# A change to a kernel

A Trainium2 kernel in Tile. Each change is traced through the code before it is run; then its result is given, and at the end why.

## The inputs

From the reference program:

~~~python
D_MODEL = 1024
BATCH = 1
SEQ = 1024
DEPTH = 1
DEC_BATCH = 8
DEC_SEQ = 16
PAST_LEN = 1024
CHUNK = 64
HEAD_DIM = 64
N_HEADS = D_MODEL // HEAD_DIM
N_HEADS_SB = N_HEADS // 2
N_HEADS_CB = N_HEADS - N_HEADS_SB
W_SB = N_HEADS_SB * HEAD_DIM
W_CB = N_HEADS_CB * HEAD_DIM
MIX_WIDTH = W_SB + W_CB
BAND_CHUNKS = 8
BAND = BAND_CHUNKS * CHUNK
REL_MAX = 128
D_FF = -(-8 * D_MODEL // (3 * 256)) * 256
PLE_DIM = 256
QBLOCK = 128
EPS = 1e-6
kernel_name = "hymba_stickbreak_chunkband_stream_step"
_drawn_inputs = setup_inputs
def setup_inputs(seed: int = 0) -> dict:
    key = jax.random.key(seed)
    ks = jax.random.split(key, 24)
    n = jax.random.normal
    f = jnp.float32
    lb = min(BAND, PAST_LEN)
    return {
        "x_prompt": n(ks[0], (BATCH, SEQ, D_MODEL), f),
        "x_sample": n(ks[1], (DEC_BATCH, DEC_SEQ, D_MODEL), f),
        "p_prompt": n(ks[2], (DEPTH, BATCH, SEQ, PLE_DIM), f),
        "p_sample": n(ks[3], (DEPTH, DEC_BATCH, DEC_SEQ, PLE_DIM), f),
        "cache_sb_k": n(ks[4], (DEPTH, DEC_BATCH, PAST_LEN, N_HEADS_SB, HEAD_DIM), f),
        "cache_sb_v": n(ks[5], (DEPTH, DEC_BATCH, PAST_LEN, N_HEADS_SB, HEAD_DIM), f),
        "cache_cb_k": n(ks[6], (DEPTH, DEC_BATCH, lb, N_HEADS_CB, HEAD_DIM), f),
        "cache_cb_v": n(ks[7], (DEPTH, DEC_BATCH, lb, N_HEADS_CB, HEAD_DIM), f),
        "g_mix": 1.0 + 0.05 * n(ks[8], (DEPTH, D_MODEL), f),
        "w_in": n(ks[9], (DEPTH, D_MODEL, 3 * MIX_WIDTH), f) * D_MODEL ** -0.5,
        "rel_table": 0.5 * n(ks[10], (DEPTH, 2 * REL_MAX + 1, N_HEADS_CB), f),
        "g_out_sb": 1.0 + 0.05 * n(ks[11], (DEPTH, W_SB), f),
        "g_out_cb": 1.0 + 0.05 * n(ks[12], (DEPTH, W_CB), f),
        "w_out": n(ks[13], (DEPTH, MIX_WIDTH, D_MODEL), f) * MIX_WIDTH ** -0.5,
        "g_ffn": 1.0 + 0.05 * n(ks[14], (DEPTH, D_MODEL), f),
        "w_gate": n(ks[15], (DEPTH, D_MODEL, D_FF), f) * D_MODEL ** -0.5,
        "w_up": n(ks[16], (DEPTH, D_MODEL, D_FF), f) * D_MODEL ** -0.5,
        "w_down": n(ks[17], (DEPTH, D_FF, D_MODEL), f) * D_FF ** -0.5,
        "g_ple": 1.0 + 0.05 * n(ks[18], (DEPTH, D_MODEL), f),
        "w_ple_gate": n(ks[19], (DEPTH, D_MODEL, D_MODEL), f) * D_MODEL ** -0.5,
        "w_ple_proj": n(ks[20], (DEPTH, PLE_DIM, D_MODEL), f) * PLE_DIM ** -0.5,
        "g_final": 1.0 + 0.05 * n(ks[21], (D_MODEL,), f),
    }
def setup_inputs(seed=0):
    import zlib
    import numpy as np
    out = dict(_drawn_inputs(seed))
    spreads = {}
    factors = {'g_ple': 21.545}
    for name, (base, spread) in spreads.items():
        noise = np.random.default_rng([zlib.crc32(name.encode()), seed]).standard_normal(out[name].shape)
        drawn = base * np.exp(spread * noise) if base else spread * noise
        out[name] = __import__('jax').numpy.asarray(drawn.astype(out[name].dtype))
    for name, factor in factors.items():
        out[name] = (out[name] * factor).astype(out[name].dtype)
    return out
~~~

## The kernel

This version passes the check below. Parts that the changes do not touch are left out, as marked.

~~~python
from contextlib import ExitStack
from itertools import zip_longest
import numpy as np
import concourse.bacc as _bacc
import concourse.bass as bass
import concourse.tile as tile
from concourse import mybir
from concourse._compat import with_exitstack
from concourse.bass_utils import run_bass_kernel_spmd as _run
from concourse.masks import make_identity
F32 = mybir.dt.float32
F32R = mybir.dt.float32r
# ... lines 13 to 17 left out
DRAM = bass.MemoryType.DRAM
P = 128
D = 1024
KT = 8
NP = 8
NT = 9
HD = 64
DFF = 2816
EPS = 1e-6
NEG = -1e30
LATE = 2
# ... lines 29 to 36 stand in the diff
    ctx: ExitStack,
    tc: tile.TileContext,
    x_prompt: bass.AP,
    x_sample: bass.AP,
    p_prompt: bass.AP,
    p_sample: bass.AP,
    cache_sb_k: bass.AP,
    cache_sb_v: bass.AP,
    cache_cb_k: bass.AP,
# ... lines 46 to 52 left out
    w_out: bass.AP,
# ... lines 54 to 72 left out
):
    nc = tc.nc
    V, A, G, T = nc.vector, nc.scalar, nc.gpsimd, nc.tensor
    cst = ctx.enter_context(tc.tile_pool(name="cst", bufs=1))
    dram = ctx.enter_context(tc.tile_pool(name="dram", bufs=1, space=DRAM))
    ident = cst.tile([P, P], F32, name="ident")
    make_identity(nc, ident)
    nhalf = cst.tile([P, 16], F32, name="nhalf")
    V.memset(nhalf, -0.5)
    g_out = cst.tile([P, KT], F32, name="g_out")
    zero = cst.tile([P, P], F32, name="zero")
    V.memset(zero, 0.0)
    x_tok = [x_prompt[0, t * P : (t + 1) * P, :] for t in range(NP)] + [x_sample.rearrange("b i d -> (b i) d")]
# ... lines 86 to 90 left out
        T.matmul(out, lhsT=ah, rhs=bh, start=start, stop=False)
        T.matmul(out, lhsT=ah, rhs=bl, start=False, stop=False)
        T.matmul(out, lhsT=al, rhs=bh, start=False, stop=stop)
# ... lines 94 to 108 left out
    def load_row(pool, src, tag):
        t_ = pool.tile([P, D], F32, name="row_" + tag, tag=tag)
        nc.sync.dma_start(t_, src.broadcast_to([P, D]))
        return t_
    class Chunks:
        def __init__(self, pool, pre, width, raws, pairs, raw_width=None):
# ... lines 115 to 117 left out
        def raw(self, src, k, n):
            r = self.pool.tile([P, self.raw_width], F32, name=self.pre + "raw", tag=self.pre + "raw", bufs=self.raws)
            v = r[:, : k * n].rearrange("p (k n) -> p k n", k=k)
            nc.sync.dma_start(v, src)
            return v
        def pair(self, k, n):
            if self.both is None:
                self.both = [self.pool.tile([P, self.pairs, self.width], F32R, name=self.pre + part) for part in ("hi", "lo")]
            self.turn = (self.turn + 1) % self.pairs
            return [t_[:, self.turn, : k * n].rearrange("p (k n) -> p k n", k=k) for t_ in self.both]
        def pairs_of(self, k):
            return [t_.rearrange("p s (k n) -> p s k n", k=k) for t_ in self.both], self.turn
        def parts(self, v, k, n, cuts, eng=None):
            h, l = self.pair(k, n)
            s = k // cuts
            for i in range(cuts):
                o = slice(i * s, (i + 1) * s)
                A.copy(h[:, o], v[:, o])
                sub(eng or G, l[:, o], v[:, o], h[:, o])
            return h, l
        def load(self, src, k, n, cuts=2):
            return self.parts(self.raw(src, k, n), k, n, cuts)
    def cols(w, c, n=256):
        return w[:, c * n : (c + 1) * n].rearrange("(k p) c -> p k c", p=P)
    class Transposed:
        def __init__(self):
            self.t = [[[None, None] for g in range(3)] for n in "hl"]
        def add(self, pool, half, name, gs=range(3)):
            for g in gs:
                for n in range(2):
                    self.t[n][g][half] = pool.tile([P, KT // 2, 384], F32R, name=f"{name}{'hl'[n]}{g}{half}")
        def rows(self, g, k):
            return [self.t[n][g][k // 4][:, k % 4] for n in range(2)]
        def tok(self, t, k):
            g, o = divmod(t, 3)
            return [v[:, o * P : (o + 1) * P] for v in self.rows(g, k)]
        def dst(self, t, half):
            g, o = divmod(t, 3)
            return [self.t[n][g][half][:, :, o * P : (o + 1) * P] for n in range(2)]
    def transposed(pst, h, hT, t):
        for half in range(2):
            dh, dl = hT.dst(t, half)
            pt = pst.tile([P, 512], F32, name="pt", tag="T")
            for j in range(4):
                c = (half * 4 + j) * P
                T.transpose(pt[:, j * P : (j + 1) * P], h[:, c : c + P], ident)
            pv = pt.rearrange("p (k n) -> p k n", k=4)
            A.copy(dh, pv)
            sub(V, dl, pv, dh)
    def normed(pool, x, g_row, t, bufs=2):
        h = pool.tile([P, D], F32, name="hrow", tag="hrow", bufs=bufs)
        ss = pool.tile([P, 1], F32, name="ss", tag="ss")
        A.activation(h, x, AF.Square, accum_out=ss)
        r = rstd_of(pool, ss, 1, 1.0 / D, "n")
        V.scalar_tensor_tensor(h, x, r[:, 0:1], g_row, op0=ALU.mult, op1=ALU.mult)
# ... lines 173 to 179 stand in the diff
    actd = [dram.tile([P, 2, NT * P], F32, name=f"act{i}") for i in range(DFF // 256)]
    actsd = [dram.tile([P, 3, 512], F32, name=f"acts{i}") for i in range(DFF // 256 - 1)]
    mixs = [dram.tile([P, 512], F32, name=f"mixs{i}") for i in range(2)]
    gated = [dram.tile([P, 4, 512], F32, name=f"gated{i}") for i in range(7)]
    kv_prompt = {(0, 1): sb_k_p, (0, 2): sb_v_p, (1, 1): cb_k_p, (1, 2): cb_v_p}
    kv_sample = {(0, 1): sb_k_s, (0, 2): sb_v_s, (1, 1): cb_k_s, (1, 2): cb_v_s}
    def qkv(ch, hT, stg, first, second):
        def parts(n, src, scale=1.0):
            both = stg.tile([P, 2, 384], F32R, name="sq", tag="sq")
            hl = [both[:, x, :n] for x in range(2)]
            if scale == 1.0:
                A.copy(hl[0], src)
                sub(V, hl[1], src, hl[0])
            else:
                A.activation(hl[0], src, AF.Copy, scale=scale)
                V.scalar_tensor_tensor(hl[1], src, scale, hl[0].bitcast(F32), op0=ALU.mult, op1=ALU.subtract)
            return [x.bitcast(F32) for x in hl]
# ... lines 197 to 199 left out
        def queries(grp, c, wts):
            wh, wl = wts
            order = [(pr, g) for pr in range(2) for g in range(3)]
            if (grp, c) == (1, 1):
                order.sort(key=lambda x: x[1])
            for pr, g in order:
                m = slice(pr * P, (pr + 1) * P)
                ps_ = ps["o"].tile([P, 384], F32, name="ps", tag="O")
                for k in range(KT):
                    mm3(ps_, wh[:, k, m], wl[:, k, m], *hT.rows(g, k), k == 0, k == KT - 1)
                transposed_out(grp, 0, c * 2 + pr, g, parts(384, ps_, (1 - 2 * grp) * HD**-0.5))
                yield
        def others(grp, w, c, wts, gs):
            wh, wl = wts
            for g in gs:
                st = stg.tile([P, 3, 256], F32, name="st", tag="st", bufs=2)
                for o in range(3):
                    ps_ = ps["o"].tile([P, 256], F32, name="ps", tag="O")
                    for k in range(KT):
                        mm3(ps_, *hT.tok(g * 3 + o, k), wh[:, k], wl[:, k], k == 0, k == KT - 1)
                    (V.tensor_copy if o % 2 else A.copy)(st[:, o], ps_)
                    yield
                if w == 1:
                    for pr in range(2):
                        pt = ps["t"].tile([P, 384], F32, name="pt", tag="T")
                        for o in range(3):
                            T.transpose(pt[:, o * P : (o + 1) * P], st[:, o, pr * P : (pr + 1) * P], ident)
                        transposed_out(grp, 1, c * 2 + pr, g, parts(384, pt))
                else:
                    for o in range(3):
                        sv = stg.tile([P, 2, 384], F32R, name="sv", tag="sq").rearrange("p a b -> p (a b)")[:, :512]
                        sv = sv.rearrange("p (h x d) -> p h x d", h=4, x=2)
# ... lines 232 to 253 left out
        def load(i, cuts=2):
            if i < len(loads):
                grp, w, c = loads[i]
                ready[loads[i]] = ch.load(cols(w_in[0], (grp * 3 + w) * 2 + c), KT, 256, cuts)
        ready[loads[0]] = first
        for i, (grp, w, c) in enumerate(loads):
# ... lines 260 to 262 left out
            if i == 0:
                for n, _ in enumerate(others(grp, w, c, wts, range(3))):
                    if n == 6:
                        ready[loads[1]] = ch.parts(second, KT, 256, 2)
                    yield
                continue
            load(i + 1)
            if w == 0:
                yield from queries(grp, c, wts)
            elif (grp, w) != (0, 2):
                yield from others(grp, w, c, wts, range(3))
            elif c == 0:
                yield from others(0, 2, 0, wts, (2,))
                yield from others(0, 2, 1, ready[0, 2, 1], (2, 0, 1))
                ch.turn = 1 - ch.turn
                load(i + 2)
                yield from others(0, 2, 0, wts, (0, 1))
    def decode(grp, ch, dk):
        nkc = (4, 2)[grp]
        ks = [("k", n, c) for n in range(8) for c in range(nkc)]
        vs = [None] * (nkc + VLAG[grp]) + [("v", n, c) for n in range(8) for c in range(nkc)]
        seq = [x for pieces in zip_longest(ks, vs) for x in pieces if x]
        raws, split = {}, {}
        def fetch(i):
            kind, n, c = seq[i]
            src = ((cache_sb_k, cache_cb_k) if kind == "k" else (cache_sb_v, cache_cb_v))[grp]
            src = src[0, n, c * 256 : (c + 1) * 256]
            raws[i] = ch.raw(src.rearrange("(n p) h d -> p n (h d)", p=P), 2, 512)
        ahead = ch.raws - 1
        for i in range(ahead):
            fetch(i)
        odd = dk.tile([P, 2], F32, name="odd")
        nc.sync.dma_start(odd, consts[:, 0:2])
        if grp == 0:
            own_place = dk.tile([P, 16], F32, name="own_place")
            nc.sync.dma_start(own_place, consts[:, 2:18])
        else:
            bias = dk.tile([P, 528], F32, name="bias")
            nc.sync.dma_start(bias, rel_new)
            A.activation(bias, bias, AF.Copy, scale=-1.0)
# ... lines 303 to 318 stand in the diff
        for t_ in qbd:
            G.memset(t_, 0.0)
        batch = [{"b": b} for b in range(8)]
        def prepare(i):
            kind, n, c = seq[i]
            st, raw = batch[n], raws.pop(i)
            b = st["b"]
            last = c == nkc - 1
            if kind == "v":
                first = [st["wn"]] if c == 0 else []
                split[i] = raw, flip(first + [st["w"][:, n * P : (n + 1) * P] for n in (2 * c, 2 * c + 1)])
                return
            if c == 0:
                q = st["q"] = qbd[n % 2]
                for half in range(2):
                    s = slice(half * 64, half * 64 + 64)
                    A.copy(q[s, :, half * 16 : half * 16 + 16], new_q[s, :, b * 16 : b * 16 + 16])
                st["w"] = dk.tile([P, nkc * 256 + 16], F32, name="wdec", tag="w", bufs=3)
                if grp == 0:
                    st["keep"] = dk.tile([P, nkc * 256 + 16], F32, name="keep", tag="keep", bufs=2)
                st["mx"] = None
            kT = dk.tile([P, 4, 272], F32, name="kT", tag="kT", bufs=AHEAD + 1)
            for m in range(2):
                pt = ps["t"].tile([P, 512], F32, name="pt", tag="T")
                for pr in range(4):
                    T.transpose(pt[:, pr * P : (pr + 1) * P], raw[:, m, pr * P : (pr + 1) * P], ident)
                (A.copy, V.tensor_copy)[m](kT[:, :, m * P : (m + 1) * P], pt.rearrange("p (k n) -> p k n", k=4))
# ... lines 346 to 348 left out
        def flip(srcs):
            pt = ps["d"].tile([P, 512], F32, name="pt", tag="T")
            for i, src in enumerate(srcs):
                T.transpose(pt[:, i * P : (i + 1) * P], src, ident)
            wt = dk.tile([P, 3, P], F32, name="wt", tag="wt", bufs=3)[:, : len(srcs)]
            A.copy(wt, pt[:, : len(srcs) * P].rearrange("p (n m) -> p n m", m=P))
            return wt
        def scores(st, c, kT, _):
            last = c == nkc - 1
            nk = 272 if last else 256
            own = slice(c * 256, c * 256 + nk)
            q, w = st["q"], st["w"][:, own]
            sc = ps["s"].tile([P, 512], F32, name="sdec", tag="S")[:, :nk]
            for pr in range(4):
                T.matmul(sc[pr * 32 : pr * 32 + 32], lhsT=q[:, pr], rhs=kT[:, pr, :nk], start=True, stop=True)
            if grp == 0:
                A.activation(w, sc, AF.Sigmoid)
                A.activation(st["keep"][:, own], sc, AF.Sigmoid, scale=-1.0)
# ... lines 367 to 371 left out
        def weights(st):
            n_old = nkc * 256
            n_all = n_old + 16
            if grp == 0:
                w, keep = st["w"], st["keep"]
# ... lines 377 to 392 left out
        def outputs(st, c, v, wt):
            blocks = [v[:, n] for n in range(2)]
            if c == 0:
                st["acc"] = ps["a"].tile([P, 2, HD], F32, name="acc", tag="A")
                blocks = [new_v] + blocks
            acc = st["acc"].rearrange("p a d -> p (a d)")
            for i, x in enumerate(blocks):
                for pr in range(4):
                    T.matmul(acc[pr * 32 : pr * 32 + 32], lhsT=wt[:, i, pr * 32 : pr * 32 + 32],
                             rhs=x[:, pr * P : (pr + 1) * P], start=(c == 0 and i == 0),
                             stop=(c == nkc - 1 and i == len(blocks) - 1))
        def finish(st):
            b, acc = st["b"], st["acc"]
            own = odd
            if st["rs"] is not None:
                own = dk.tile([P, 2], F32, name="own", tag="own", bufs=2)
                V.tensor_scalar(own, odd, st["rs"], None, op0=ALU.mult)
            ss = dk.tile([P, 1], F32, name="ssd", tag="ssd", bufs=2)
            on = dk.tile([P, 64], F32, name="on", tag="on", bufs=2)
            ow = dk.tile([P, 64], F32, name="ow", tag="ow", bufs=2)
            V.tensor_scalar(on, acc[:, 0], own[:, 0:1], None, op0=ALU.mult)
            V.scalar_tensor_tensor(on, acc[:, 1], own[:, 1:2], on, op0=ALU.mult, op1=ALU.add)
            A.activation(ow, on, AF.Square, accum_out=ss)
            r = rstd_of(dk, ss, 1, 1.0 / HD, "d")
            V.tensor_scalar(ow, on, r[:, 0:1], None, op0=ALU.mult)
            nc.sync.dma_start(mixs[grp][b * 16 : b * 16 + 16, :].rearrange("i (h d) -> h i d", h=8), ow)
        steps, at = [], 0
        for pieces in zip_longest(ks, vs):
            n = sum(x is not None for x in pieces)
            steps.append(range(at, at + n))
            at += n
        yield
        for i in steps[0]:
            prepare(i)
        for j, step in enumerate(steps):
            for i in step:
                if i + ahead < len(seq):
                    fetch(i + ahead)
            for i in steps[j + 1] if j + 1 < len(steps) else ():
                prepare(i)
            for i in step:
                kind, n, c = seq[i]
                (scores if kind == "k" else outputs)(batch[n], c, *split.pop(i))
            for i in step:
                kind, n, c = seq[i]
# ... lines 438 to 444 stand in the diff
            st = {"pr": pr, "grp": grp}
            if grp:
                st["rs"] = ap_.tile([P, 2, NP], F32, name="rsum", tag="rsum", bufs=2)
            return st
        def head(st, hh):
            grp, pr = st["grp"], st["pr"]
            hs = slice(hh * 64, hh * 64 + 64)
            (qh, ql), (kh, kl) = [[qkT[grp][w][x][pr] for x in range(2)] for w in range(2)]
            qk = ap_.tile([P, 3 * D], F32R, name="qk", tag="qk", bufs=2)
            for j, parts in enumerate(((qh, ql), (kh, kh), (kl, kl))):
                for i in range(2):
                    nc.sync.dma_start(qk[i * 64 : i * 64 + 64, j * D : (j + 1) * D].bitcast(F32), parts[i][hs, :D])
            st[hh] = dict(zip(("qq", "kkh", "kkl"), (qk[:, j * D : (j + 1) * D] for j in range(3))))
            if st["grp"] and (pr or hh or "early" in ps):
                bias(st, hh)
        def values(st, hh):
            grp, pr = st["grp"], st["pr"]
            vk = ap_.tile([P, D], F32R, name="vk", tag="vk", bufs=2)
            hc = ((pr % 2) * 2 + hh) * P
            nc.sync.dma_start(
                vk.bitcast(F32).rearrange("p (t n) -> p t n", t=NP),
                vhl[grp][pr // 2, : NP * P, hc : hc + P].rearrange("(t p) n -> p t n", p=P),
            )
# ... lines 468 to 474 stand in the diff
            if st["pr"] or hh:
                G.tensor_scalar(toep, toep, -1.0, None, op0=ALU.mult)
            else:
                A.activation(toep, toep, AF.Copy, scale=-1.0)
            G.memset(toep[0:64, 576:640], -NEG)
            G.memset(toep[64:128, 0:64], -NEG)
            st[hh]["toep"] = toep
        def scores(st, hh, t):
            grp, hd = st["grp"], st[hh]
            if grp and "toep" not in hd:
# ... lines 485 to 487 left out
            w = ap_.tile([P, (t + 1) * P], F32, name="w", tag=f"wa{t}")[:, :n]
            if not grp:
                keep = ap_.tile([P, (7, 8, 6)[t % 3] * P], F32, name="keep", tag=f"keep{t % 3}")[:, :n]
# ... lines 491 to 493 left out
            for lo, hi in ((0, cut), (cut, n)):
                if lo == hi:
                    break
                sc = ps["s"].tile([P, 512], F32, name="S", tag="S")[:, : hi - lo]
                kc = slice(kb0 * P + lo, kb0 * P + hi)
                T.matmul(sc, lhsT=hd["qq"][:, qs], rhs=hd["kkh"][:, kc], start=True, stop=False)
                T.matmul(sc, lhsT=hd["qq"][:, qs], rhs=hd["kkl"][:, kc], start=False, stop=True)
                if not grp:
                    A.activation(w[:, lo:hi], sc, AF.Sigmoid)
                    A.activation(keep[:, lo:hi], sc, AF.Sigmoid, scale=-1.0)
                else:
                    m = ap_.tile([P, 1], F32, name="mxp", tag="mxp", bufs=6)
                    V.tensor_tensor_reduce(w[:, lo:hi], sc, hd["toep"][:, 640 - n + lo : 640 - n + hi], 1.0,
                                           3e38 if mx is None else mx, ALU.add, ALU.min, accum_out=m)
                    mx = m
            if not grp:
                between(keep, ident)
                G.memset(w[:, n - 1 :], 0.0)
                kept.append(G.tensor_tensor(w[:, : n - 1], w[:, : n - 1], keep[:, 1:], op=ALU.mult))
            else:
                A.activation(w, w, AF.Exp, bias=mx, scale=-1.0, accum_out=st["rs"][:, hh, t : t + 1])
            return w
        def flip(st, hh, t, w):
# ... lines 517 to 519 left out
            base = max(0, 2 * g - 4) if grp else 0
            if t % 2 == 0:
                st["wt"] = [ap_.tile([P, 6 + g % 2 * 2, 256], F32R, name=f"wt{n}", tag=f"wta{n}{g % 2}") for n in "hl"]
            wth, wtl = st["wt"]
            nb = t + 1 - kb0
            for c0 in range(0, nb, 4):
                c1 = min(c0 + 4, nb)
                pt = ps["t"].tile([P, 512], F32, name="pt", tag="T")
                for c in range(c0, c1):
                    T.transpose(pt[:, (c - c0) * P : (c - c0 + 1) * P], w[:, c * P : (c + 1) * P], ident)
                pv = pt[:, : (c1 - c0) * P].rearrange("p (k n) -> p k n", n=P)
                ks = slice(kb0 + c0 - base, kb0 + c1 - base)
                qs = slice((t % 2) * P, (t % 2) * P + P)
                A.copy(wth[:, ks, qs], pv)
                sub(V, wtl[:, ks, qs], pv, wth[:, ks, qs])
            return st["wt"]
        def outputs(st, hh, g, wt):
            wth, wtl = wt
            grp = st["grp"]
            base = max(0, 2 * g - 4) if grp else 0
            nkb = 2 * g + 2 - base
            po = ps["t"].tile([P, 512], F32, name="po", tag="T")
            order = [2 * g] + [kb for kb in range(base, 2 * g + 2) if kb != 2 * g]
            for i, kb in enumerate(order):
                c0, c1 = 0, 256
                if kb == 2 * g + 1:
                    c0 = P
                if grp and kb == 2 * g - 4:
                    c1 = P
# ... lines 549 to 561 stand in the diff
                pt = ps["t"].tile([P, 512], F32, name="pt", tag="T")
                for t in range(4):
                    T.transpose(pt[:, t * P : (t + 1) * P], st["ob"][:, (g * 4 + t) * P : (g * 4 + t + 1) * P], ident)
                V.tensor_reduce(own[:, g * 4 : g * 4 + 4], pt.rearrange("p (t x d) -> p t d x", t=4, x=2), axis=AX.X,
                                op=ALU.add)
            sq = st["ob"][:, : NP * HD].rearrange("p (t d) -> p t d", t=NP)
            A.activation(sq, own, AF.Square)
            V.tensor_reduce(st["ss"][:, hh], sq, axis=AX.X, op=ALU.add)
        def finish(st, hh):
            p8, osb = st["grp"] * 4 + st["pr"], st["osb"]
            ss = st["ss"][:, hh]
            if st["grp"]:
                rs = st["rs"][:, hh]
                V.reciprocal(rs, rs)
                V.tensor_tensor(ss, ss, rs, op=ALU.mult)
                V.tensor_tensor(ss, ss, rs, op=ALU.mult)
                r = rstd_of(ap_, ss, NP, 1.0 / HD, "o")
                G.tensor_tensor(r, r, rs, op=ALU.mult)
            else:
# ... lines 581 to 587 stand in the diff
        def run(p8s):
            units = [(pr, hh, t) for pr in p8s for hh in range(2) for t in range(NP)]
            ws, wts = {}, {}
            for i in range(len(units) + lag + 4):
                if i < len(units):
                    pr, hh, t = units[i]
                    if t == 4:
                        values(st[pr], hh)
# ... lines 596 to 606 left out
                if 0 <= j < len(units):
                    pr, hh, t = units[j]
                    wts[j] = flip(st[pr], hh, t, ws.pop(j))
                k = j - 2
                if 0 <= k < len(units):
                    pr, hh, t = units[k]
                    wt = wts.pop(k)
# ... lines 614 to 616 left out
                if 0 <= m < len(units) and units[m][2] == NP - 1:
                    turn(st[units[m][0]], units[m][1])
                    finish(st[units[m][0]], units[m][1])
                yield
        st, done = {0: prepare(0)}, []
        head(st[0], 0)
        return run, st, done
    left, right = ExitStack(), ExitStack()
    ps = {}
    def pool(stack, name, side, bufs=1):
        return stack.enter_context(tc.tile_pool(name=name, bufs=bufs, side=side, reuse_waits="tile"))
    def banks(stack, side, **n):
        for k, m in n.items():
            ps[k] = stack.enter_context(
                tc.tile_pool(name=f"ps_{k}_{len(pool_names)}", bufs=m, space=PSUM, side=side, reuse_waits="tile")
            )
            pool_names.append(k)
    pool_names = []
    def advance(main, side, ratio, steps=None):
# ... lines 636 to 645 left out
    ch = Chunks(pool(ctx, "w1", "left"), "w", 2048, 1, 2)
# ... lines 647 to 651 left out
    hT = Transposed()
    for g in range(3):
        for half in range(2):
            hT.add(hp, half, "hT", (g,))
    all_engines = {getattr(mybir.EngineType, e) for e in ("PE", "Activation", "DVE", "Pool", "SP")}
    with tc.tile_pool(name="x1", bufs=2, side="right") as xp, tc.manual_schedule(engines=all_engines):
        xs = []
        for t in range(NT):
            xs.append(xp.tile([P, D], F32, name="x", tag="x", bufs=NT))
            nc.sync.dma_start(xs[t], x_tok[t])
            if t == 0:
                g1 = xp.tile([1, D], F32, name="g1", bufs=1)
                nc.sync.dma_start(g1, g_mix[0:1, :])
                w0 = ch.pool.tile([P, KT, 256], F32, name="wraw", tag="wraw", bufs=1)
# ... lines 666 to 669 left out
        g_row = ps["g"].tile([P, D], F32, name="g_row")
        for o in (0, 512):
            T.matmul(g_row[:, o : o + 512], lhsT=ones, rhs=g1[:, o : o + 512], start=True, stop=True)
        def row(t):
            return normed(xp, xs[t], g_row, t, 4)
        rows = [row(0)]
        w_first = ch.pair(KT, 256)
# ... lines 677 to 680 left out
        transposed(ps["t"], rows.pop(0), hT, 0)
        rows += [row(1), row(2)]
        project = qkv(ch, hT, stg, w_first, ch.raw(cols(w_in[0], 3), KT, 256))
        next(project)
        transposed(ps["t"], rows.pop(0), hT, 1)
        for t in range(2, NT):
            if t + 1 < NT:
                rows.append(row(t + 1))
            transposed(ps["t"], rows.pop(0), hT, t)
            next(project)
    start.close()
    banks(first, "left", t=2, s=1)
    advance(project, None, 0, 36 - (NT - 1))
    for i, g in enumerate((g_out_sb, g_out_cb)):
        nc.sync.dma_start(g_out[:, i * 4 : i * 4 + 4], g.rearrange("o (k p) -> p (o k)", p=P))
    dstack = ExitStack()
    banks(dstack, "right", d=2, a=1)
    dp = pool(first, "dA", "left")
    dec = decode(0, Chunks(dp, "d", 1024, RAWS, 2), dp)
    with tc.manual_schedule(engines={mybir.EngineType.PE}):
        advance(project, dec, R2, 30)
        for _ in dec:
            pass
    first.close()
    dstack.close()
    banks(left, "left", s=2, t=4)
    at = pool(left, "at", "left")
    run, pairs, done = attention(at, ps, LAG)
    att = run(range(8))
# ... lines 710 to 718 stand in the diff
        def turned(t):
            pn = pp.tile([P, 256], F32, name="pn", tag="pn")
            nc.sync.dma_start(pn, p_tok[t])
            pt = ps["t"].tile([P, 512], F32, name="pt", tag="T")
            for j in range(2):
                T.transpose(pt[:, j * P : (j + 1) * P], pn[:, j * P : (j + 1) * P], ident)
            pT = [pp.tile([P, 2, P], F32R, name=f"pT{n}", tag=f"pT{n}", bufs=PT) for n in "hl"]
            pv = pt[:, :256].rearrange("p (k n) -> p k n", k=2)
# ... lines 727 to 732 stand in the diff
            pT = nxt
            for c in range(2):
                cs = slice(c * 512, c * 512 + 512)
                ps_ = ps["s"].tile([P, 512], F32, name="pj", tag="S")
                for k in range(2):
                    mm3(ps_, pT[0][:, k], pT[1][:, k], wj[0][:, k, cs], wj[1][:, k, cs], k == 0, k == 1)
# ... lines 739 to 744 stand in the diff
    def chain(*parts):
        for p_ in parts:
            yield from p_
    def along(a, b, ratio, due):
        for _ in a:
            yield
            due += ratio
            while due >= 1.0:
                due -= 1.0
                if next(b, "end") != "end":
                    yield
        yield from b
    next(dec)
    advance(att, dec, 0, 3)
    beside = along(dec, embed(), 1.2, -3.0)
    advance(att, beside, 1.0, 40)
# ... lines 761 to 852 stand in the diff
    fstack, xstack = ExitStack(), ExitStack()
    fp = pool(fstack, "forms", "left")
    xg = pool(xstack, "xg", "left")
    ps_o = ctx.enter_context(tc.tile_pool(name="p3o", bufs=4, space=PSUM, reuse_waits="tile"))
    ps_t = ctx.enter_context(tc.tile_pool(name="p3t", bufs=4, space=PSUM, reuse_waits="tile"))
    def bank(n=512):
        return ps_o.tile([P, 512], F32, name="ps", tag="O")[:, :n]
    def tbank(n=512):
        return ps_t.tile([P, 512], F32, name="pt", tag="T")[:, :n]
# ... lines 862 to 866 left out
    def gate_up(i):
        return ch.raw(cols((w_gate, w_up)[i % 2][0], i // 2), KT, 256)
    def gate_up_parts(v, eng=None):
        return ch.parts(v, KT, 256, 4, eng)
    def part_of(w, v, half, eng):
        for i in (0, 2):
            o = slice(half * 4 + i, half * 4 + i + 2)
            A.copy(w[0][:, o], v[:, o])
            sub(eng, w[1][:, o], v[:, o], w[0][:, o])
    raw = gate_up(0)
    def four(v):
        return v.rearrange("p (k n) -> p k n", k=4)
    def fetch(t, half):
        x = xg.tile([P, 512], F32, name="x" + "ab"[half], tag="x" + "ab"[half], bufs=(4, 2)[half])
        nc.sync.dma_start(x, resid[t * P : (t + 1) * P, half * 512 : half * 512 + 512])
        xs[t, half] = x
    def lower(t, half):
        acc = bank()
        for k in range(4):
            mm3(acc, *hT.tok(t, 4 + k), w_b[half][0][:, k], w_b[half][1][:, k], k == 0, k == 3)
        x = xs[t, half]
        V.tensor_tensor(x, x, acc, op=ALU.add)
        nc.sync.dma_start(x1d[t * P : (t + 1) * P, half * 512 : half * 512 + 512], x)
    def squares_of(t, i, x):
        if not i:
            sums_of[t] = xg.tile([P, 2], F32, name="ss", tag="ss", bufs=2)
        junk = (h8[0][:, 0:4] if t == NP else T4[0][:, :, (t % 4) * P : (t % 4 + 1) * P])
        A.activation(junk, four(x), AF.Square, accum_out=sums_of[t][:, i : i + 1])
    def weighed(t):
        x = xs[t, 0]
        squares_of(t, 0, x)
        G.tensor_tensor(x, x, g_row[:, :512], op=ALU.mult)
    def normed_halves(t):
        x = [xs.pop((t, half)) for half in range(2)]
# ... lines 901 to 906 left out
        V.tensor_scalar(r, r, EPS, None, op0=ALU.add)
# ... lines 908 to 912 left out
    def spread(t, h):
        pt = [four(tbank()) for _ in range(2)]
# ... lines 915 to 918 left out
        if t < 4 or t == NP:
            dst = [[v[:, i * 4 : i * 4 + 4] for v in h8] for i in range(2)] if t == NP else [
# ... lines 921 to 929 left out
        if t < NP - 1:
            A.copy(B22[0][:, :, s], q1)
        V.tensor_tensor(t1, v, p0, op=ALU.subtract)
        V.tensor_tensor(q0, q1, v, op=ALU.subtract)
        V.tensor_tensor(v, q1, t1, op=ALU.subtract)
        if t == NP - 1:
# ... lines 936 to 938 left out
            V.tensor_tensor(p1, p1, v, op=ALU.subtract)
# ... lines 940 to 946 left out
        V.tensor_tensor(p1, p1, v, op=ALU.subtract)
# ... lines 948 to 951 left out
    def product(out, a, b, more=False):
        for k in range(4):
            for n, (x, y) in enumerate(((0, 0), (0, 1), (1, 0))):
                T.matmul(out, lhsT=a[x][:, k], rhs=b[y][:, k], start=(not more and k == 0 and n == 0),
# ... lines 956 to 958 left out
    def decoded(w, e, ks=range(KT)):
        for k in ks:
# ... lines 961 to 968 left out
    def sums(v):
        (a11, a12), (a21, a22) = [[v[:, k * 4 : k * 4 + 4, f * P : (f + 1) * P] for k in range(2)] for f in range(2)]
        s1, s2, s3, s4 = [p4.tile([P, 4, P], F32, name=f"s{i}", tag=f"s{i}", bufs=1) for i in (1, 2, 3, 4)]
        V.tensor_tensor(s1, a21, a22, op=ALU.add)
        V.tensor_tensor(s2, s1, a11, op=ALU.subtract)
        V.tensor_tensor(s3, a11, a21, op=ALU.subtract)
        V.tensor_tensor(s4, a12, s2, op=ALU.subtract)
        return s1, s2, s3, s4
    def sum_parts(i, v, eng=G):
        out = [p4.tile([P, 4, P], F32R, name=f"S{i}{n}", tag=f"S{i}{n}", bufs=1) for n in "hl"]
# ... lines 979 to 985 stand in the diff
        for i in range(NT + SKEW):
            if i == SKEW:
                planned.enter_context(tc.manual_schedule(engines={mybir.EngineType.PE}))
            j = i - SKEW
            if i + 1 < NT:
                fetch(order[i + 1], 0)
            if 0 <= j + 1 < NT:
                fetch(order[j + 1], 1)
            if i < NT:
                lower(order[i], 0)
# ... lines 996 to 999 left out
            weighed(order[j])
            lower(order[j], 1)
            if j == NT - 1:
                planned.enter_context(tc.manual_schedule(engines={mybir.EngineType.PE, mybir.EngineType.Activation, mybir.EngineType.DVE}))
            if j == NT - 2:
                w = ch.pair(KT, 256)
                part_of(w, raw, 0, V)
            if rows:
                spread(*rows.pop())
            if j == NT - 1:
                e = decoded(w, bank(256), range(4))
            rows.append((order[j], normed_halves(order[j])))
        part_of(w, raw, 1, G)
        hstack[1].close()
        p4 = pool(hstack[0], "ph4", "right", 2)
        s = sums(raw)
        S = {1: sum_parts(1, s, V)}
        a, u2 = first(w)
        spread(*rows.pop())
# ... lines 1019 to 1022 left out
    with tc.tile_pool(name="ph4b", bufs=2, side="right", reuse_waits="tile") as p4b:
        def halved(out, src, other):
            if other is not None:
                V.tensor_tensor(out, other, src, op=ALU.mult)
                return
            t_ = p4b.tile([P, 512], F32, name="tmp", tag="tmp")
            A.activation(t_, src, AF.Sigmoid)
            V.tensor_tensor(out, t_, src, op=ALU.mult)
# ... lines 1031 to 1033 left out
        for i in range(n_chunk):
# ... lines 1035 to 1043 left out
            elif up:
                wts, place = ch.pairs_of(KT)
                both = tbank().rearrange("p (s n) -> p s n", s=2)
# ... lines 1047 to 1049 left out
            if more and i:
                raw = gate_up(i + 1)
# ... lines 1052 to 1062 left out
            if not i:
                raw = gate_up(1)
# ... lines 1065 to 1075 left out
            def done(f, n, src):
# ... lines 1077 to 1096 left out
            if up:
                su = p4b.tile([P, 3, 512], F32, name="su", tag="su", bufs=1)
                def turned(sg=sg, dec8=dec8, su=su, cf=i // 2):
                    pt = tbank(256)
# ... lines 1101 to 1121 left out
        def fetch_down(d, f, keep=None):
            src = w_down[0, d * 512 : (d + 1) * 512, :].rearrange("(x f p) c -> f p x c", x=2, f=2)[f]
# ... lines 1124 to 1133 left out
        def raws(d):
# ... lines 1135 to 1146 left out
    def put(pair, i, src, eng=G):
# ... lines 1148 to 1192 left out
        V.tensor_tensor(o, o, src, op=ALU.add)
# ... lines 1194 to 1198 left out
    got = next(now)
# ... lines 1200 to 1233 left out
    for d in range(nd):
        if d:
            ahead = raws(d + 1) if d + 1 < nd else None
        if ahead is None:
# ... lines 1238 to 1240 left out
            for f in range(2):
                a_last.append(sB.tile([P, 2, NT * P], F32, name="actr", tag="actr", bufs=4)[:, 0])
                nc.sync.dma_start(a_last[f], actd[2 * nd][:, f])
        A2, W21, A1, W11, d8 = got
        got = next(now)
# ... lines 1246 to 1259 left out
        got = next(now)
# ... lines 1261 to 1272 left out
        got = next(now)
# ... lines 1274 to 1283 left out
        if ahead is not None:
            now = forms(ahead)
            got = next(now)
# ... lines 1287 to 1304 left out
        for half in range(2):
# ... lines 1306 to 1324 left out
        for half in range(2):
# ... lines 1326 to 1338 left out
        V.tensor_scalar(r, r, EPS, None, op0=ALU.add)
# ... lines 1340 to 1349 left out
    def turned_tile(h):
        pt = [four(tbank()) for _ in range(2)]
# ... lines 1352 to 1380 left out
        V.tensor_tensor(s1, v, q1, op=ALU.add)
        V.tensor_tensor(s2, s1, p0, op=ALU.subtract)
        V.tensor_tensor(v, p0, v, op=ALU.subtract)
        V.tensor_tensor(s4, p1, s2, op=ALU.subtract)
# ... lines 1385 to 1449 left out
        V.tensor_tensor(u, u, b, op=ALU.add)
# ... lines 1451 to 1453 left out
        V.tensor_tensor(u3, u, c, op=ALU.add)
# ... lines 1455 to 1465 left out
        V.tensor_tensor(u3, u3, d, op=ALU.add)
# ... lines 1467 to 1470 left out
        V.tensor_tensor(u4, u, c, op=ALU.add)
# ... lines 1472 to 1474 left out
        V.tensor_tensor(u, u, d, op=ALU.add)
# ... lines 1476 to 1483 left out
        for j, (half, f) in enumerate(terms):
# ... lines 1485 to 1531 left out
~~~

## The check

Each version is built for the chip and then run in the instruction-level simulator with its race detector on. The run must end, and the outputs must be finite and agree with the reference within bounds. A version can fail by a data race, a semaphore race, a deadlock, NaN or inf, wrong values, a read of memory that it has not written, or a refusal by the build. The simulator fills memory that was never written with NaN and refuses most reads of bytes that still belong to an earlier tile. Tile gives a tile its slot at its first write; tiles of one tag take their slots in the order in which the code first writes them, while other ready work may be reordered; a deadlock over slots is found when the kernel is built.

## Change 1, to the kernel above

~~~diff
--- before.py
+++ after.py
@@ -29,8 +29,7 @@
 SKEW = 2
 R2 = 1.2
 LAG, RAWS, PT = 5, 7, 2
-HELD = 4
-ORDER = [0, 4, 1, 5, 2, 6, 8, 3, 7]
+FIRST = 2
 VLAG, AHEAD = (2, 1), 2
 @with_exitstack
 def tile_hymba_step(
@@ -173,7 +172,7 @@
         return h
     qkT = [[[dram.tile([4, P, NT * P], F32, name=f"{nm}T{g}{n}") for n in "hl"] for nm in "qk"] for g in range(2)]
     vhl = [dram.tile([2, NT * P, 512], F32, name=f"v{g}") for g in range(2)]
-    mixp = [dram.tile([P, NP, P], F32, name=f"mixp{i}") for i in range(5)]
+    mixp = [dram.tile([P, NP, P], F32, name=f"mixp{i}") for i in range(4)]
     proj = dram.tile([NT * P, D], F32, name="proj")
     resid = dram.tile([NT * P, D], F32, name="resid")
     x1d = dram.tile([NT * P, D], F32, name="x1d")
@@ -303,16 +302,19 @@
         parts = {}
         for what in "qk":
             for x in range(2):
-                t_ = dk.tile([P, 4, P], F32, name=f"s{what}{x}", tag="slo" if x else f"s{what}", bufs=1)
+                if x and grp:
+                    t_ = ps["early"].tile([P, 512], F32, name=f"s{what}{x}", tag="pjo", bufs=2)
+                    t_ = t_.rearrange("p (c n) -> p c n", c=4)
+                else:
+                    t_ = dk.tile([P, 4, P], F32, name=f"s{what}{x}", tag="slo" if x else f"s{what}", bufs=1)
                 nc.sync.dma_start(t_, qkT[grp]["qk".index(what)][x][:, :, NP * P :].rearrange("c p n -> p c n"))
                 parts.setdefault(what, []).append(t_)
             G.tensor_tensor(parts[what][0], parts[what][0], parts[what][1], op=ALU.add)
         new_q, new_k = parts["q"][0], parts["k"][0]
-        sv = dk.tile([P, 2, 4, 2, HD], F32R, name="sv")
-        nc.sync.dma_start(sv.bitcast(F32).rearrange("p c h x d -> p c (h x d)"),
-                          vhl[grp][:, NP * P :, :].rearrange("c p n -> p c n"))
+        both = dk.tile([P, 2 * 512], F32, name="draw", tag="draw", bufs=ch.raws) if grp else dk.tile([P, 1024], F32, name="sv")
+        nc.sync.dma_start(both.rearrange("p (c n) -> p c n", c=2), vhl[grp][:, NP * P :, :].rearrange("c p n -> p c n"))
         new_v = dk.tile([P, 2, 4, HD], F32, name="nv")
-        both = sv.bitcast(F32)
+        both = both.rearrange("p (c h x d) -> p c h x d", c=2, h=4, x=2)
         G.tensor_tensor(new_v, both[:, :, :, 0, :], both[:, :, :, 1, :], op=ALU.add)
         new_v = new_v.rearrange("p c h d -> p (c h d)")
         qbd = [dk.tile([P, 4, 32], F32, name=f"qbd{i}") for i in range(2)]
@@ -438,7 +440,7 @@
                 if c == nkc - 1:
                     (weights if kind == "k" else finish)(batch[n])
             yield
-    kept, last_out = [], []
+    kept = []
     def attention(ap_, ps, lag):
         def prepare(p8):
             grp, pr = divmod(p8, 4)
@@ -468,7 +470,7 @@
             st[hh]["v"] = vk.rearrange("p (t x d) -> p t x d", t=NP, x=2)
         def bias(st, hh):
             if st["pr"] or hh:
-                toep = ap_.tile([P, (8 - hh * 2) * P], F32, name="toep", tag=f"keep{1 + hh}")[:, :640]
+                toep = ap_.tile([P, (7 - hh) * P], F32, name="toep", tag=f"keep{2 * hh}")[:, :640]
             else:
                 toep = ps["early"].tile([P, 640], F32, name="toep", tag="toep", bufs=1)
             nc.sync.dma_start(toep, rel[st["pr"] * 2 + hh])
@@ -549,13 +551,16 @@
                 vs = st[hh]["v"][:, kb].rearrange("p a d -> p (a d)")
                 dst = po[:, c0:c1]
                 T.matmul(dst, lhsT=vs, rhs=wth[:, kb - base, c0:c1], start=(i == 0), stop=False)
-                last_out[:] = [T.matmul(dst, lhsT=vs, rhs=wtl[:, kb - base, c0:c1], start=False, stop=(i == nkb - 1))]
+                T.matmul(dst, lhsT=vs, rhs=wtl[:, kb - base, c0:c1], start=False, stop=(i == nkb - 1))
             if g == 0:
                 st["ob"] = ap_.tile([P, D], F32, name="ob", tag="ob", bufs=1)
             A.copy(st["ob"][:, g * 256 : g * 256 + 256], po[:, :256])
         def turn(st, hh):
             if hh == 0:
-                st["osb"] = ap_.tile([P, NP, P], F32, name="osb", tag="osb", bufs=1)
+                if st["grp"] and st["pr"] % 2:
+                    st["osb"] = ap_.tile([P, NP * P], F32, name="osb", tag="keep1").rearrange("p (t n) -> p t n", t=NP)
+                else:
+                    st["osb"] = ap_.tile([P, NP, P], F32, name="osb", tag="osb", bufs=1)
                 st["ss"] = ap_.tile([P, 2, NP], F32, name="sso", tag="sso", bufs=2)
             own = st["osb"][:, :, hh * HD : (hh + 1) * HD]
             for g in range(2):
@@ -581,7 +586,7 @@
                 r = rstd_of(ap_, ss, NP, 1.0 / HD, "o")
             own = osb[:, :, hh * HD : (hh + 1) * HD]
             (V if p8 + hh == 8 else G).tensor_tensor(own, own, r.unsqueeze(2).broadcast_to([P, NP, HD]), op=ALU.mult)
-            if hh and p8 < 5:
+            if hh and p8 < 4:
                 nc.sync.dma_start(mixp[p8], osb)
             if hh:
                 done.append(p8)
@@ -710,9 +715,37 @@
     advance(project, att, 1.95)
     right.close()
     banks(dstack, "right", d=1, a=1)
+    hT = Transposed()
+    hT.add(pool(left, "hg", "left"), 0, "hU", (0,))
     dp = pool(dstack, "dB", "right")
     dec = decode(1, Chunks(dp, "d", 1024, RAWS - 1, 2), dp)
     pp = ps["early"] = pool(dstack, "pp", "right", 2)
+    def turn_mix(k, g, srcs, pt):
+        for o, src in enumerate(srcs):
+            T.transpose(pt[:, o * P : (o + 1) * P], src, ident)
+        h, l = hT.rows(g, k)
+        gk = g_out[:, k : k + 1]
+        A.activation(h, pt, AF.Copy, scale=gk)
+        V.scalar_tensor_tensor(l, pt, gk, h.bitcast(F32), op0=ALU.mult, op1=ALU.subtract)
+    def out_raw(grp, c):
+        return ch.raw(w_out[0, grp * 512 : grp * 512 + 512, c * 512 : (c + 1) * 512].rearrange("(k p) c -> p k c", p=P),
+                      4, 512)
+    half_weights = []
+    def first_turns():
+        r = ch.pool.tile([P, 2048], F32, name="wraw", tag="wraw", bufs=1)
+        r = r[:, : 4 * 384].rearrange("p (k t n) -> p k t n", k=4, t=3)
+        for k in range(4):
+            nc.sync.dma_start(r[:, k], mixp[k][:, :3])
+        yield
+        yield
+        for k in range(4):
+            pt = ps["t"].tile([P, 512], F32, name="pt", tag="T")[:, :384]
+            turn_mix(k, 0, [r[:, k, o] for o in range(3)], pt)
+            yield
+        half_weights.append(ch.parts(out_raw(0, 0), 4, 512, 2))
+        yield
+        yield
+        half_weights.append(out_raw(0, 1))
     def embed():
         with tc.issue_after(kept[-1].ins):
             wj = ch.load(w_ple_proj[0].rearrange("(k p) c -> p k c", p=P), 2, D)
@@ -727,6 +760,7 @@
             A.copy(pT[0], pv)
             sub(V, pT[1], pv, pT[0])
             return pT
+        beginning = first_turns()
         nxt = turned(0)
         yield
         for t in range(NT):
@@ -739,6 +773,8 @@
                 o = pp.tile([P, 512], F32, name="pjo", tag="pjo", bufs=2)
                 A.copy(o, ps_)
                 nc.sync.dma_start(proj[t * P : (t + 1) * P, cs], o)
+                if t * 2 + c >= FIRST:
+                    next(beginning, None)
                 if c == 0 and t + 1 < NT:
                     nxt = turned(t + 1)
                 yield
@@ -761,92 +797,70 @@
     for _ in beside:
         pass
     dstack.close()
-    hT = Transposed()
     hstack = [ExitStack(), ExitStack()]
-    for half in (1, 0):
-        hT.add(pool(hstack[half], f"h3{half}", "right"), half, "hU")
+    hT.add(pool(hstack[1], "h31", "right"), 1, "hU")
+    hT.add(pool(hstack[0], "h30", "right"), 0, "hU", (1, 2))
     mp = pool(dstack, "mp", "right", 2)
     banks(dstack, "right", m=2)
-    own = [at.tile([P, 7 * P], F32, name="mixs0", tag="keep0")[:, :512], mp.tile([P, 512], F32, name="mixs1", bufs=1)]
-    nc.sync.dma_start(own[0], mixs[0])
-    def sources(k, g, src):
-        return [src[:, o] for o in range(min(3, NP - g * 3))] + [own[k // 4][:, k % 4 * P : k % 4 * P + P]] * (g == 2)
+    own = mp.tile([P, 512], F32, name="mixs1", bufs=1)
     def fetch_mix(k, g):
         n = min(3, NP - g * 3)
         m = mp.tile([P, 3, P], F32, name="mixn", tag="mixn", bufs=3)
         nc.sync.dma_start(m[:, :n], mixp[k][:, g * 3 : g * 3 + n])
-        return sources(k, g, m)
-    def turn_mix(k, g, srcs):
-        pt = ps["m"].tile([P, 384], F32, name="pt", tag="M")
-        for o, src in enumerate(srcs):
-            T.transpose(pt[:, o * P : (o + 1) * P], src, ident)
-        h, l = hT.rows(g, k)
-        gk = g_out[:, k : k + 1]
-        turned_mix[:] = [A.activation(h, pt, AF.Copy, scale=gk)]
-        V.scalar_tensor_tensor(l, pt, gk, h.bitcast(F32), op0=ALU.mult, op1=ALU.subtract)
-    def mix(ks):
-        got = []
-        for k in ks:
-            for g in range(3):
-                got.append((k, g, fetch_mix(k, g)))
-                if len(got) > 2:
-                    turn_mix(*got.pop(0))
-                yield
-        for x in got:
-            turn_mix(*x)
-            yield
+        if n < 3:
+            nc.sync.dma_start(m[:, 2], mixs[0][:, k * P : (k + 1) * P])
+        return [m[:, o] for o in range(3)]
+    def mbank(n):
+        return ps["m"].tile([P, 512], F32, name="acc", tag="M")[:, :n]
     def direct(k):
         for g in range(3):
-            turn_mix(k, g, sources(k, g, pairs[k]["osb"][:, g * 3 : min(g * 3 + 3, NP)]))
+            n = min(3, NP - g * 3)
+            srcs = [pairs[k]["osb"][:, g * 3 + o] for o in range(n)] + [own[:, (k - 4) * P : (k - 3) * P]] * (3 - n)
+            turn_mix(k, g, srcs, mbank(384))
             yield
     def half_tile(t, c, wh, wl):
         cs = slice(c * 512, (c + 1) * 512)
         xs = mp.tile([P, 512], F32, name="xs", tag="xs", bufs=3)
         nc.sync.dma_start(xs, x_tok[t][:, cs])
-        acc = ps["m"].tile([P, 512], F32, name="acc", tag="M")
+        acc = mbank(512)
         for k in range(4):
             mm3(acc, *hT.tok(t, k), wh[:, k], wl[:, k], k == 0, k == 3)
         V.tensor_tensor(xs, xs, acc, op=ALU.add)
         nc.sync.dma_start(resid[t * P : (t + 1) * P, cs], xs)
     def half_out():
-        yield from mix(range(5))
-        for c in range(2):
-            wh, wl = out_weights(0, c)
-            if c:
-                held.append((wh, wl))
-            for t in ORDER if c == 0 else ORDER[:-HELD]:
-                half_tile(t, c, wh, wl)
-                yield
-    def first_done(rest):
-        for _ in range(3):
-            next(rest)
+        turns = [(k, g) for g in (1, 2) for k in range(4)]
+        got = [fetch_mix(*x) for x in turns[:3]]
+        for t in range(NT):
+            half_tile(t, 0, *half_weights[0])
             yield
-        nc.sync.dma_start(own[1], mixs[1])
-        for k in (5, 6):
+            for _ in range(2):
+                if turns:
+                    turn_mix(*turns.pop(0), got.pop(0), mbank(384))
+                    if len(turns) > 2:
+                        got.append(fetch_mix(*turns[2]))
+                    yield
+        w = ch.parts(half_weights[1], 4, 512, 2)
+        for t in range(NT):
+            half_tile(t, 1, *w)
+            yield
+    def as_done(rest):
+        yield next(rest)
+        nc.sync.dma_start(own, mixs[1])
+        for k in (4, 5, 6):
             while k not in done:
-                next(rest, None)
-                yield
+                yield next(rest, None)
+            yield next(rest, None)
             yield from direct(k)
         yield from rest
-    def out_raw(grp, c):
-        return ch.raw(w_out[0, grp * 512 : grp * 512 + 512, c * 512 : (c + 1) * 512].rearrange("(k p) c -> p k c", p=P),
-                      4, 512)
-    def out_weights(grp, c):
-        return ch.parts(out_raw(grp, c), 4, 512, 2)
-    held, turned_mix = [], []
-    side = first_done(half_out())
+    side = as_done(half_out())
     advance(att, side, 1.0)
     for _ in side:
         pass
-    with tc.issue_after(last_out[0].ins):
-        for t in ORDER[-HELD:]:
-            half_tile(t, 1, *held[0])
     for _ in direct(7):
         pass
-    w_b = [out_weights(1, 0)]
-    w_b1 = out_raw(1, 1)
-    with tc.issue_after(turned_mix[0].ins):
-        w_b.append(ch.parts(w_b1, 4, 512, 2, V))
+    def out_weights(grp, c):
+        return ch.parts(out_raw(grp, c), 4, 512, 2)
+    w_b = [out_weights(1, c) for c in range(2)]
     left.close()
     dstack.close()
     hstack[0].close()
@@ -979,7 +993,7 @@
         marks[:] = A.copy(out[0], v[i]), sub(eng, out[1], v[i], out[0])
         return out
     marks = []
-    order = ORDER
+    order = [0, 4, 1, 5, 2, 6, 8, 3, 7]
     xs, sums_of, first_half, rows = {}, {}, {}, []
     fetch(order[0], 0)
     with ExitStack() as planned:
~~~

### Trace

1. Hunks in the diff's order.
 - Constants: `HELD` and `ORDER` go, `FIRST = 2` comes.
 - `mixp`: five DRAM tiles become four.
 - `decode`: for group 1, `sq1`/`sk1` move to `ps["early"]` tag `pjo`, and the value tile `both` moves to tag `draw`.
 - `last_out` goes.
 - `bias`: `toep` moves to tags `keep0`/`keep2`.
 - `turn`: `osb` of odd group-1 pairs moves to tag `keep1`.
 - `finish`: stores to `mixp` only for `p8 < 4`.
 - New pool `hg` holds half 0, group 0 of the new `hT`. `turn_mix`, `out_raw` and `first_turns` are defined earlier.
 - `embed` steps `beginning` once `t * 2 + c >= FIRST`.
 - Tail: `half_out`, `as_done`, `direct`, `mbank` are rewritten; `order` is a literal.

2. Does `ps["early"]` exist when `decode(1, ...)` asks for it? `decode` is a generator, so its body starts at `next(dec)`, after `pp = ps["early"] = pool(...)`. Both users of `pjo` are `[P, 512]` F32, `bufs=2`. `sq1` and `sk1` are each read by one `G.tensor_tensor` in SBUF, then released before `embed` needs the tag. Group 0 takes the `else` branch.

3. The `draw` tag for `both`. `ch.raws` is `RAWS - 1 = 6`, `ahead = 5`. Five raws plus `both` fill six slots. `fetch(5)` needs one freed: `prepare(0)` is emitted first and its transposes free raw 0; the add into `new_v` frees `both`. Bytes: 2·512·4 = 4096, the view `c h x d` = 2·4·2·64 = 1024 elements. No slot cycle appears.

4. `keep` tags. Sizes are 7P, 8P, 6P. `toep` asks `(7 - hh) * P`: 7P in `keep0`, 6P = 768 in `keep2`, and 640 fits both. `osb` asks 8P in `keep1`. Group 1 makes no `keep` tiles. Pair 5's `osb` is reused by pair 7, pair 4's by pair 6; `direct(4)` and `direct(5)` supply the last reads.

5. Will those direct turns be emitted in time? With 128 units and `lag + 4` extra trips, pair 6's first `turn` falls near trip 112 and pair 7's near 128. `as_done` starts after roughly 101 attention steps and reaches `direct(4)` on its third step and `direct(5)` a few later, near trip 110. The slots turn over in code order.

6. `half_out`. `turns` are (1,0..3),(2,0..3); three fetches fill `mixn`. After t=0: (1,0),(1,1). After t=1: (1,2),(1,3). After t=2: (2,0),(2,1). After t=3: (2,2),(2,3). Tile t=3 reads group 1, ready; t=6 reads group 2, ready. Each pop appends `fetch_mix(*turns[2])` while more than two remain, so `got` keeps step. For group 2, n=2 and the third block comes from `mixs[0]`, 128 columns. `direct` adds one block of `own` for g=2, loaded beforehand from `mixs[1]`.

7. Weight pairs. `wj` takes one of the two pair slots, `half_weights[0]` the other, the second half then takes `wj`'s slot after `embed`, and `out_weights(1, 0)` the first again. `first_turns` takes nine calls to end; indices 2..17 give sixteen. `wraw` is single: mix rows, raw (0,0), raw (0,1), each converted or turned before the next is written.

8. PSUM: `s=2, t=4` plus `d, a` or `m=2` is eight banks. `turn_mix` reads one PSUM tensor input on VectorE, which the Trainium skill's PSUM page allows. SBUF: `hg` adds 2·4·384·4 = 12288 bytes beside decode, with 6144 saved by `slo` and `sv`; the total cannot be formed. `left.close()` ends `hg` after the last half-0 read; `lower` reads half 1 only.

9. Who writes `mixp[0..3]` before `first_turns` reads them? Formerly all reads came after the decode phase. Now `nc.sync.dma_start(r[:, k], mixp[k][:, :3])` for k=3 is emitted in the fourth step of `embed` (t=1, c=0, index 2). Tile makes dependencies from what was emitted earlier, so the store must have been emitted first. The counts matter.

10. Steps of `project`: keys 4·9, queries 4·6, values 18+18, total 96 as far as the printed yields show. 8 + 28 = 36 are used first (9+9+6+6+3+3, agreeing with group 2 of the values being complete), then 30. Remaining: 30, at ratio 1.95, gives about 58 attention steps. `advance(att, dec, 0, 3)` makes 61.

11. `along(dec, embed(), 1.2, -3.0)`: four decode steps, first `embed` step at 5, decode 6, `embed` second at 7, decode 8 (the sum is just under 1.0), `embed` third at 9, fourth at 10. At ratio 1.0 the attention has then made about 71 steps, trips 0..70.

12. Pair 3's last unit is 63. `j` trails by lag 5, `k = j - 2`, and the tail of the loop, `lag + 4`, suits `m = j - 4`: `finish` at trip 72, the seventy-third step. Even `m = j - 3` gives trip 71. The line setting `m` and the body of `advance` are left out, so a step or two is uncertain. On the printed numbers the store `mixp[3]` is emitted after the read, and nothing closes this: `first_turns` never looks at `done`, unlike `as_done`.

13. Weighing. Slots, shapes, banks and weight turns hold. The exposed place is the read of `mixp[3]` at `FIRST = 2`, which the count places one or two attention steps before its store; that would be a read of DRAM never written. The margin is small and rests partly on unprinted lines; the space of `hg` is a lesser doubt. The forecast is an unwritten read, held with moderate confidence.

Verdict before the run: it reads memory that it has not written, or goes out of bounds (chance of passing: 45 in 100).

### Result

The version produced NaN or inf.

~~~text
NonfiniteError: mixp3_83 has 49152 nan elements, 100%
~~~

## Trying a fix

Step 12 found this fault. `mixp3_83` is `mixp[3]`, and 49152 is 128·3·128, exactly the slice `mixp[3][:, :3]` that `first_turns` loads. `FIRST` alone starts that load before `finish` emits the store; the repair must await pair 3 in `done`.

~~~diff
--- before.py
+++ after.py
@@ -774,5 +774,5 @@
                 A.copy(o, ps_)
                 nc.sync.dma_start(proj[t * P : (t + 1) * P, cs], o)
-                if t * 2 + c >= FIRST:
+                if t * 2 + c >= FIRST and 3 in done:
                     next(beginning, None)
                 if c == 0 and t + 1 < NT:
~~~

`finish` appends 3 to `done` only after emitting the store to `mixp[3]`, so all four loads now follow their stores. By the count the gate opens near index 3 or 4; `first_turns` needs nine calls and can start as late as index 9. Both half weights should therefore be ready. The main remaining risk is a second fault in the rewritten tail, which the NaN stop may have hidden. Chance of passing: 85 in 100.

The patched version passed the check.

The pass confirms that ordering the loads behind pair 3's store removes the NaN; the patched version was not run on a chip. The gate cures the fault and gives up only the earliest start. "Must await pair 3 in `done`" is too strong, since a larger `FIRST` could also delay the load. The forecast's "index 3 or 4" rests partly on left-out lines. If the gate opened after index 9, `half_weights` would stay incomplete; draining `beginning` after the loop would mend that.

## Why change 1 failed

The deciding rule is Tile's: dependencies come from what has been traced so far. A store traced after a read can only be ordered behind it, and cannot supply its data.

Before the change, position alone protected these reads: `mix` ran inside `half_out`, which started only after `beside` was drained, long after pair 3 had finished.

A chip would be harmed too (not run): the DMA would move whatever DRAM held, and wrong rows would enter `hT`.

The trace in hindsight. The forecast named the right fault, an unwritten read, though the run reported it under NaN or inf. Steps 9 to 12 decided it and hold in their conclusion.

Step 12 rested on left-out lines, for `m` and `advance`, and step 10 on the body of `advance` and the unseen contents of `loads`; the result confirms that the read came first, but not the margin of one or two. Step 8's open space doubt is settled: the build went through, and the patched version keeps `hg`.

To carry over. When a change moves a read into a generator interleaved with the one that stores the data, count the steps to check that the store is emitted first, or look for a guard such as a test on `done`; Tile does not make a read wait for a store traced after it.
